# A change to a kernel

A Trainium2 kernel in raw Bass. Each change is traced through the code before it is run; then its result is given, and at the end why.

## The inputs

From the reference program:

~~~python
D_MODEL = 2048
BATCH = 1
SEQ = 512
DEPTH = 1
PLE_DIM = 256
D_CONV = D_MODEL // 2
CONV_K = 3
D_REC = D_MODEL // 2
HG_HEAD_DIM = 128
HG_HEADS = D_REC // HG_HEAD_DIM
HG_VDIM = D_REC // HG_HEADS
CHUNK = 64
EPS = 1e-6
LB_FLOOR = 1e-30
IN_SPLITS = [D_CONV, D_CONV, D_CONV, D_CONV,
             D_REC, D_REC, D_REC, D_REC,
             D_MODEL, D_MODEL]
IN_COLS = sum(IN_SPLITS)
ATTN_WIDTH = D_MODEL // 2
HEAD_DIM_ATTN = 128
N_HEADS_ATTN = ATTN_WIDTH // HEAD_DIM_ATTN
DILATION_PATTERNS = ((128, 1), (512, 4), (2048, 16))
RET_WIDTH = D_MODEL // 2
N_HEADS_RET = 4
RET_V_DIM = RET_WIDTH // N_HEADS_RET
RET_QK_DIM = RET_V_DIM // 2
RET_CHUNK = 128
MIX_WIDTH = ATTN_WIDTH + RET_WIDTH
IN_SPLIT_SIZES = (ATTN_WIDTH, ATTN_WIDTH, ATTN_WIDTH, ATTN_WIDTH,
                  N_HEADS_RET * RET_QK_DIM, N_HEADS_RET * RET_QK_DIM, RET_WIDTH, RET_WIDTH)
IN_PROJ_WIDTH = sum(IN_SPLIT_SIZES)
NORM_EPS = 1e-6
MASK_VALUE = -1e30
_drawn_inputs = setup_inputs
def setup_inputs(seed=0):
    out = dict(first_inputs(seed))
    for name, value in second_inputs(seed + 1).items():
        if name != "x":
            out[name + "_2"] = value
    return out
def setup_inputs(seed=0):
    import zlib
    import numpy as np
    out = dict(_drawn_inputs(seed))
    spreads = {}
    factors = {'norm_mix_g': 3.964,
     'hg_norm_g': 8.0,
     'ple_norm_g': 8.0,
     'final_norm_g': 2.703,
     'norm_gain_2': 8.0,
     'b_ada_2': 3.572,
     'final_gain_2': 2.844}
    for name, (base, spread) in spreads.items():
        noise = np.random.default_rng([zlib.crc32(name.encode()), seed]).standard_normal(out[name].shape)
        drawn = base * np.exp(spread * noise) if base else spread * noise
        out[name] = __import__('jax').numpy.asarray(drawn.astype(out[name].dtype))
    for name, factor in factors.items():
        out[name] = (out[name] * factor).astype(out[name].dtype)
    return out
~~~

## The kernel

This version passes the check below. Parts that the changes do not touch are left out, as marked.

~~~python
from collections import deque
import numpy as np
import concourse.bass as bass
from concourse import mybir
F32 = mybir.dt.float32
F32R = mybir.dt.float32r
F16 = mybir.dt.float16
U16 = mybir.dt.uint16
ALU = mybir.AluOpType
ACT = mybir.ActivationFunctionType
S = 512
D = 2048
EPS = 1e-6
# ... lines 14 to 29 left out
class Signal:
    def __init__(self, nc, name, by=1):
        self.sem, self.by, self.n, self.at = nc.alloc_semaphore(name), by, 0, {}
    def step(self, *events):
        self.n += self.by
        for e in events:
            assert e not in self.at, e
            self.at[e] = self.n
        return self.by
# ... lines 39 to 41 left out
    def wait_ge(self, signal, value):
        if self.met.get(signal, 0) < value:
            self.e.wait_ge(signal.sem, value)
            self.met[signal] = value
# ... lines 46 to 79 left out
def idle(n):
    for _ in range(n):
        yield
class Turns:
    def __init__(self):
        self.chores, self.specials, self.pace, self.owed = deque(), deque(), 1.0, 0.0
# ... lines 86 to 149 left out
EARLY, LATE = slice(0, 384), slice(384, 512)
# ... lines 151 to 164 left out
def build(nc, xT, pT, vec, logits, cst, masks, ident, w_in, w_a, w_b, w_o, w_gate, w_proj,
# ... lines 166 to 168 left out
    T, A, V, G, Y = (Engine(e) for e in (nc.tensor, nc.scalar, nc.vector, nc.gpsimd, nc.sync))
    base = 16512
    def sb(name, shape, dt, at):
        return nc.alloc_sbuf_tensor_at(name, [128] + shape, dt, offset=base + at)
# ... lines 173 to 179 left out
    ONES = ONES_R[:, :].bitcast(F32)
# ... lines 181 to 183 left out
    VV = sb("V", [NVEC], F32, C0 + 3072)
# ... lines 185 to 187 left out
    W0 = C0 + 3680 + 4 * NVEC
# ... lines 189 to 202 left out
    def vcol(name, j):
        a, w = VEC[name]
        assert j < w
        return VV[:, a + j:a + j + 1]
# ... lines 207 to 209 left out
    bank = [nc.alloc_psum_tensor(f"bank{i}", [128, 512], F32) for i in range(8)]
    dense = Signal(nc, "dense_matmuls")
    side = Signal(nc, "side_matmuls")
# ... lines 213 to 225 left out
    stored = Signal(nc, "out_stored", 16)
# ... lines 227 to 232 left out
    turned = [Signal(nc, f"probabilities_turned{u}", 16) for u in range(2)]
    age = list(range(8))
    held = {b: None for b in range(8)}
    banks = {}
# ... lines 237 to 243 left out
    def special_bank(key, by, event):
        b = take(1, NDENSE, 8)[0]
        banks[key] = b
        was, held[b] = held[b], (by, event)
        return bank[b], was
# ... lines 249 to 251 left out
    def pe_dense(name, xh, xl, ready, swap=False, kmap=None, fed=False, cols=slice(0, 512)):
        nk = NK[name]
        mine = take(4, 0, NDENSE)
        banks[name] = mine
# ... lines 256 to 258 left out
        for k in range(nk):
# ... lines 260 to 267 left out
            for q, i, parts in work:
# ... lines 269 to 277 left out
                for j in parts:
# ... lines 279 to 289 left out
                    ins = nc.tensor.matmul(bank[b][:, cols], l, r[:, cols], start=first, stop=final)
                    done = [(name, i)] * (j == 2 and q == nk - 1)
                    done += [("unit", n)] * (j == 2 and k % 2 == 1 and (q, i) == work[-1][:2])
                    if done:
                        ins.then_inc(dense.sem, dense.step(*done))
# ... lines 295 to 363 left out
    def load_unit():
# ... lines 365 to 367 left out
        if m >= NRAW:
            Y.wait_ge(lo, (yield lo, m - NRAW))
            if 0 <= m - NRAW - FIRST["qr", 0] < 8:
                Y.wait_ge(dve, (yield dve, ("bq", 2 * (m - NRAW - FIRST["qr", 0]) + 1)))
# ... lines 372 to 382 left out
    def ones_sum(out, src, event=None, start=True, stop=True):
        ins = nc.tensor.matmul(out[:, :], ONES, src, start=start, stop=stop)
        if event:
            ins.then_inc(side.sem, side.step(event))
# ... lines 387 to 390 left out
    def rsqrt_act(key, m, y):
        A.use(LNEXP)
        A.wait_ge(dve, (yield dve, (key, "m")))
        nc.scalar.activation(y, m, ACT.Ln).then_inc(act.sem, act.step((key, "ln")))
        A.wait_ge(act, (yield act, (key, "ln")))
        nc.scalar.activation(y, y, ACT.Exp, scale=-0.5).then_inc(act.sem, act.step((key, "y")))
# ... lines 397 to 399 left out
    def mean_dve(key, scale, m, eps=EPS):
        V.wait_ge(side, (yield side, (key, "sum")))
# ... lines 402 to 426 left out
    VN = sb("VN", [4, 512], F32, W0 + 24576)
# ... lines 428 to 435 left out
    AT = sb("AT", [512], F32, W0 + 86272)
    KT = sb("KT", [3, 128], F32, W0 + 88320)
    ST = sb("ST", [3, 128], F32, W0 + 89856)
# ... lines 439 to 441 left out
    ATD = AT[:, :].rearrange("p (c x) -> p c x", x=128)
    CH = [slice(128 * c, 128 * c + 128) for c in range(4)]
# ... lines 444 to 516 left out
    def norm0_pe():
        b, was = special_bank("r0", dve, ("r0", "m"))
# ... lines 519 to 523 left out
    def bound_act():
# ... lines 525 to 528 left out
        nc.scalar.activation(L1P, OML, ACT.Ln).then_inc(act.sem, act.step("lb_l1p"))
        A.wait_ge(dve, (yield dve, "lb_scaled"))
        nc.scalar.activation(A8, T8, ACT.Ln).then_inc(act.sem, act.step("lb_ln"))
# ... lines 532 to 553 left out
    def forget_act(half):
# ... lines 555 to 583 left out
        for i in range(4):
            A.wait_ge(act, (yield act, ("f_exp", half, i)))
            nc.scalar.activation(FT[i], FT[i], ACT.Ln, bias=1.0).then_inc(act.sem, act.step(("f_ln", half, i)))
# ... lines 587 to 609 left out
    def forget_dve(half):
# ... lines 611 to 617 left out
        for i in range(4):
            V.wait_ge(dense, (yield dense, (("fl", half), i)))
# ... lines 620 to 653 left out
    QUERIES = XX[:, 1]
    BEFORE_END, AFTER_START = slice(0, 384), slice(128, 512)
    def late(t, lev):
        h = 1 << (lev - 1)
        return t.rearrange("p (n x) -> p n x", x=2 * h)[:, :, h:]
    def hgrn_pe(i, hh):
        half = hh // 4
        kk, q = KK[:, i], Q[:, i]
        def product_bank(levels):
            b, was = special_bank(("prod", hh, levels[0]), dve, ("take", hh, levels[-1]))
            for lev in levels:
                banks["prod", hh, lev] = banks["prod", hh, levels[0]]
            if was:
                T.wait_ge(was[0], (yield was))
# ... lines 668 to 678 left out
        def within_tiles(lev, b, at):
            h = 1 << (lev - 1)
            T.wait_ge(dve, (yield dve, ("xl", hh, lev)))
            for n in range(16):
# ... lines 683 to 685 left out
                ins = nc.tensor.matmul(b[y:y + 32, c].rearrange("p (n x) -> p n x", x=h), t,
# ... lines 687 to 695 left out
        def across_halves(b):
            T.wait_ge(dve, (yield dve, ("xl", hh, 7)))
            x = level_rows(7)
            for n in range(8):
                c, p = n // 2, n % 2
                ins = tile_product(b, 64 * (c % 2) + 32 * p, 64 + 64 * (c // 2),
                                   x[:, 64 * n - 32 * p:64 * n - 32 * p + 32], x[:, 128 * c + 64:128 * c + 128])
            return ins
        def chunk_sums(b):
# ... lines 705 to 708 left out
            for c in range(3):
                ins = nc.tensor.matmul(b[:, CH[c]], KT[:, c], VN[:, c, 128 * i:128 * i + 128], start=True, stop=True)
            ins.then_inc(side.sem, side.step(("sums", hh)))
# ... lines 712 to 716 left out
        ins = yield from within_tiles(3, b, 256)
        ins.then_inc(side.sem, side.step(("prod", hh, 3)))
# ... lines 719 to 725 left out
        ins = yield from across_halves(b)
        ins.then_inc(side.sem, side.step(("prod", hh, 7)))
        yield
        yield from idle(3)
        b, was = special_bank(("sums", hh), dve, ("state", hh, 2))
        T.wait_ge(was[0], (yield was))
# ... lines 732 to 734 left out
        b, was = special_bank(("av", hh), dve, ("scaled", hh))
        T.wait_ge(was[0], (yield was))
# ... lines 737 to 739 left out
        for c in range(4):
            ins = nc.tensor.matmul(b[:, CH[c]], AT[:, CH[c]], VN[:, c, 128 * i:128 * i + 128],
                                   start=True, stop=c == 0)
            if c:
                ins = nc.tensor.matmul(b[:, CH[c]], QUERIES[:, CH[c]], ST[:, c - 1], start=False, stop=True)
            if c == 3:
                ins.then_inc(side.sem, side.step(("av", hh)))
# ... lines 747 to 799 left out
    def hgrn_dve(i, hh):
        half = hh // 4
        lf, kk, q, r = LF[:, i], KK[:, i], Q[:, i], RR[:, :]
        def take_diagonal():
# ... lines 804 to 810 left out
            for y in range(0, 128, 32):
# ... lines 812 to 814 left out
                ins = nc.vector.copy_predicated(ATD[rows, :, rows], msk, src)
            ins.then_inc(dve.sem, dve.step(("take", hh, 0)))
        def take_pairs():
# ... lines 818 to 820 left out
            for y in range(0, 128, 32):
# ... lines 822 to 824 left out
                ins = nc.vector.copy_predicated(ATD[rows, :, y + 1:y + 32:2], msk, src)
            ins.then_inc(dve.sem, dve.step(("take", hh, 1)))
# ... lines 827 to 835 left out
        def take_across(lev):
# ... lines 837 to 840 left out
            for odd in range(2):
                for p in range(2):
# ... lines 843 to 848 left out
                    ins = nc.vector.tensor_copy(dst, src)
            ins.then_inc(dve.sem, dve.step(("take", hh, lev)))
        for lev in range(1, 8):
# ... lines 852 to 869 left out
            else:
                X = level_rows(lev)
# ... lines 872 to 930 left out
        nc.vector.tensor_reduce(NO[:, 0], EE[:, 0].rearrange("p (c d) -> p c d", c=4), mybir.AxisListType.X, ALU.add
                                ).then_inc(dve.sem, dve.step((("hn", hh), "sum")))
        V.wait_ge(dve, (yield dve, (("hn", hh), "sum")))
# ... lines 934 to 977 left out
    def conv_dve(half):
        for i in range(4):
# ... lines 980 to 989 left out
            nc.vector.scalar_tensor_tensor(out=YA[:, j], in0=CGB[:, i, 2:514], scalar=vcol("conv", 16 + j),
# ... lines 991 to 994 left out
    def silu_act(name, tmp):
        for i in range(4):
            A.wait_ge(dense, (yield dense, (name, i)))
# ... lines 998 to 1004 left out
    def silu_dve(name, dst, ready=()):
        for i in range(4):
# ... lines 1007 to 1010 left out
            if name[0] == "og":
# ... lines 1012 to 1014 left out
                nc.vector.scalar_tensor_tensor(out=dst[i], in0=dst[i], scalar=vcol("hg_g", j), in1=TMP[:, i % 2],
# ... lines 1016 to 1043 left out
    def ada_sp():
        Y.wait_ge(xlo, (yield xlo, ("ya", 7)))
        Y.wait_ge(dve, (yield dve, ("silu", ("og", 1), 3)))
# ... lines 1047 to 1050 left out
        for n in range(192):
            q, t = divmod(n, 48)
            if n + 3 < 192:
                Y.wait_ge(dve, (yield dve, ("ada", n)))
# ... lines 1055 to 1106 left out
    BQ = sb("BQ", [512], F32, W0 + 98688)
# ... lines 1108 to 1113 left out
    def load_xt(i):
        Y.wait_ge(xlo, (yield xlo, ("m", 4 * i + 3)))
        nc.sync.dma_start(XT[:, 4 * i:4 * i + 4], xv[:, 4 * i:4 * i + 4]
                          ).then_inc(ld[f"xt{i}"].sem, ld[f"xt{i}"].step(0))
    def feed_g_act():
        for k in range(16):
            A.wait_ge(dve, (yield dve, ("gn", k)))
            A.wait_ge(dense, (yield dense, (("wo", 3), 3)))
            nc.scalar.activation(XH[:, k], GT[:, k % 4], ACT.Copy, scale=vcol("ple_g", k)
                                 ).then_inc(xhi.sem, xhi.step(("g", k)))
            yield
    def feed_g_dve():
        for k in range(17):
            if k < 16:
                V.wait_ge(dve, (yield dve, ("r_ple", "r")))
                if k < 4:
                    V.wait_ge(side, (yield side, ("r_ple", "sum")))
# ... lines 1131 to 1135 left out
            if k > 0:
                V.wait_ge(xhi, (yield xhi, ("g", k - 1)))
                nc.vector.scalar_tensor_tensor(
                    out=XL[:, k - 1], in0=GT[:, (k - 1) % 4], scalar=vcol("ple_g", k - 1),
# ... lines 1140 to 1142 left out
    def feed_xg_act():
        A.wait_ge(dve, (yield dve, "gf"))
        for k in range(16):
            A.wait_ge(dve, (yield dve, ("x2", k)))
            A.wait_ge(dense, (yield dense, ("unit", FIRST["gate", 3] + k // 2)))
            nc.scalar.activation(XH[:, k], X1[:, k], ACT.Copy, scale=GF[:, k:k + 1]
# ... lines 1149 to 1158 left out
    def feed_h2_act():
        A.wait_ge(dve, (yield dve, "mod"))
        for k in range(16):
            A.wait_ge(dve, (yield dve, ("h2n", k)))
            A.wait_ge(dense, (yield dense, ("unit", FIRST["qr", 0] + k // 2)))
            nc.scalar.activation(XH[:, k], GT[:, k % 4], ACT.Identity, bias=MOD[:, k:k + 1]
# ... lines 1165 to 1194 left out
    def spill_dve():
        V.wait_ge(dve, (yield dve, ("r_1", "r")))
        V.wait_ge(pool, (yield pool, ("acc2", 11)))
        for k in range(16):
            V.wait_ge(dve, (yield dve, ("h2n", min(k + 1, 15))))
            nc.vector.scalar_tensor_tensor(out=X1[:, k], in0=X1[:, k], scalar=vcol("fin_g", k), in1=R1,
                                           op0=ALU.mult, op1=ALU.mult).then_inc(dve.sem, dve.step(("x3", k)))
            yield
    def spill_sp():
        for k in range(16):
            if k % 4 == 3:
                Y.wait_ge(dve, (yield dve, ("x3", k)))
                nc.sync.dma_start(x3_dram[:, k - 3:k + 1], X1[:, k - 3:k + 1]
                                  ).then_inc(spilled.sem, spilled.step(k))
            if k == 15:
                Y.wait_ge(dve, (yield dve, "mod"))
# ... lines 1211 to 1214 left out
    YY = sb("Y", [16, 512], F32, W0 + 32768)
# ... lines 1216 to 1224 left out
    KR = [sb("KR0", [4, 512], F32R, W0 + 16384), sb("KR1", [4, 512], F32R, W0)]
    VAR = [sb("VR0", [4, 512], F32R, W0 + 24576), sb("VR1", [4, 512], F32R, W0 + 8192)]
    TR = sb("TR", [4, 512], F32R, W0 + 81408)
# ... lines 1228 to 1287 left out
    def retention_pe(r, left):
        for c in range(4):
            if c == 0:
                yield
            b, was = special_bank(("rs", r, c), dve, ("rp", r, c))
            T.wait_ge(was[0], (yield was))
# ... lines 1294 to 1299 left out
        for u in range(2):
            b, was = special_bank(("rv", r, u), act, ("ry", r, u))
            T.wait_ge(was[0], (yield was))
            T.wait_ge(act, (yield act, ("rvh", r, u)))
            T.wait_ge(dve, (yield dve, ("rvl", r, u)))
            for c in range(4):
                T.wait_ge(act, (yield act, ("rph", r, c)))
                T.wait_ge(dve, (yield dve, ("rpl", r, c)))
                ins = three(b[:, :], TR[:, 2 + u, 128 * c:128 * c + 128],
                            VR[:, c, 256 * r + 128 * u:256 * r + 128 * u + 128],
                            prob_high("r", r)[:, c], PL2[:, c], start=c == 0, stop=c == 3)
                if c == 3:
                    ins.then_inc(side.sem, side.step(("rv", r, u)))
            yield
        yield
        b, was = special_bank(("rn", r), dve, (("rn", r), "m"))
        T.wait_ge(was[0], (yield was))
        T.wait_ge(act, (yield act, ("rsqh", r)))
        T.wait_ge(dve, (yield dve, ("rsql", r)))
        ones_sum2(b, TQ[:, 1], TQ[:, 0], (("rn", r), "sum"))
# ... lines 1320 to 1322 left out
    def retention_act(r, left):
# ... lines 1324 to 1331 left out
        nc.scalar.activation(TB[:, :], CT[:, 0], ACT.Exp, scale=LG[:, r:r + 1]
                             ).then_inc(act.sem, act.step(("rex", r)))
        nc.scalar.activation(TP, CT[:, 1], ACT.Exp, scale=LG[:, 4 + r:5 + r]
# ... lines 1335 to 1347 left out
        for u in range(2):
# ... lines 1349 to 1353 left out
            nc.scalar.activation(TN[:, u], YY[:, 8 + 2 * r + u], ACT.Square
# ... lines 1355 to 1415 left out
    def attention_pe(h, left):
        half, j = h // 4, h % 4
        def scores(i):
            b, was = special_bank(("as", h, i), dve, ("amax", h, i))
            T.wait_ge(was[0], (yield was))
# ... lines 1421 to 1432 left out
        yield from idle(4)
    def values_pe(h):
        half, j = h // 4, h % 4
        b, was = special_bank(("av", 8 + h), act, ("ay", h))
        T.wait_ge(was[0], (yield was))
# ... lines 1438 to 1441 left out
        for c in range(4):
            ins = three(b[:, :], KR[half][:, j, 128 * c:128 * c + 128],
                        VAR[half][:, c, 128 * j:128 * j + 128], prob_high("h", h)[:, c], PL2[:, c],
                        start=c == 0, stop=c == 3)
            if c == 3:
                ins.then_inc(side.sem, side.step(("ao", h)))
    def last_values_pe(left):
        yield from idle(3)
# ... lines 1450 to 1452 left out
    def attention_act(h, left):
        def soft(i):
# ... lines 1455 to 1457 left out
            nc.scalar.activation(PP[:, i % 2], PP[:, i % 2], ACT.Exp, bias=st[:, 1:2]
# ... lines 1459 to 1462 left out
        for i in range(4):
# ... lines 1464 to 1475 left out
            nc.scalar.activation(PP[:, i % 2], PP[:, i % 2], ACT.Copy, scale=st[:, 3:4]
# ... lines 1477 to 1485 left out
        yield from idle(2)
    def turned_act(h, u):
        A.wait_ge(turned[u], (yield turned[u], (h, u)))
# ... lines 1489 to 1499 left out
    def last_values_act(left):
        yield from turned_act(7, 1)
        yield from idle(4)
# ... lines 1503 to 1505 left out
    def attention_dve(h, left):
# ... lines 1507 to 1528 left out
        def turn(i):
            u = i // 2
            V.wait_ge(act, (yield act, ("an", h, i)))
            if h:
                V.wait_ge(turned[u], (yield turned[u], (h - 1, u)))
# ... lines 1534 to 1588 left out
    def attention_sp(h):
        for u in range(2):
            yield from idle(3 if u else 5)
            Y.wait_ge(dve, (yield dve, ("atr", h, 2 * u)))
            Y.wait_ge(dve, (yield dve, ("atr", h, 2 * u + 1)))
            Y.wait_ge(side, (yield side, ("ao", h - 1) if h else ("rv", 3, 1)))
            for sj in range(4):
                for ti in range(4):
                    nc.sync.dma_start(PTQ[32 * sj:32 * sj + 32, ti:16:4, 64 * u:64 * u + 64],
                                      ZT[h // 4][u][32 * ti:32 * ti + 32, sj:16:4].rearrange("p c t x -> p c (t x)")
                                      ).then_inc(turned[u].sem, turned[u].step(*([(h, u)] if sj == ti == 3 else [])))
            yield
        yield from idle(2)
    TZ = sb("TZ", [4, 512], F32, W0 + 81408)
    X3 = sb("X3", [16, 512], F32, W0)
    A2 = sb("A2", [512], F32, W0 + 73728)
# ... lines 1605 to 1611 stand in the diff
    ZBASE = (8, 12, 0, 4)
    def y_made(k):
        return (dve, ("y", k)) if k >= 8 else (act, ("ay", k))
    def z_rest_dve(zb):
        for i in range(4):
            V.wait_ge(act, (yield act, ("zsig", zb + i)))
            V.wait_ge(ev_d, (yield ev_d, (("z", zb), i)))
# ... lines 1619 to 1621 left out
    def feed_y_act():
        for k in KORDER:
            A.wait_ge(dve, (yield dve, ("gated", k)))
            A.wait_ge(dense, (yield dense, ("unit", FIRST["z", 4] + k // 2)))
# ... lines 1626 to 1634 left out
    def pe():
        shared[0] = True
        turns = pe_turns
# ... lines 1638 to 1657 left out
        turns.specials.append(idle(8))
# ... lines 1659 to 1663 left out
        for g in range(4):
            yield from pe_dense(("gb", g), XH, XL, "h")
            if g == 3:
# ... lines 1667 to 1669 left out
                turns.specials.append(idle(16))
# ... lines 1671 to 1673 left out
        for g in range(4):
            yield from pe_dense(("proj", g), PH, PL, "p")
            if g == 0:
                b, was = special_bank("r_ple", dve, ("r_ple", "m"))
                T.wait_ge(was[0], (yield was))
                T.wait_ge(pool, (yield pool, ("acc1", 15)))
                ones_sum(b, AC[:, 0], ("r_ple", "sum"))
                turns.specials.append(idle(16))
# ... lines 1682 to 1708 left out
                yield from turns.finish(turns.specials)
        shared[0] = True
        for b in (7, 6):
            age.remove(b)
            age.insert(2, b)
# ... lines 1714 to 1720 stand in the diff
    def second_norm_pe():
        yield from idle(5)
        keys = ("r_12", "r_1", "bias")
        taken = [special_bank(key, dve, "bias" if key == "bias" else (key, "m")) for key in keys]
        for n, key in enumerate(keys):
            age.remove(banks[key])
            age.insert(n, banks[key])
        for n, key in enumerate(keys[:2]):
            b, was = taken[n]
            T.wait_ge(was[0], (yield was))
            T.wait_ge(dve, (yield dve, ("acc2", 15, 0)))
            T.wait_ge(dve, (yield dve, "acc12"))
            ones_sum(b, AC[:, 1 - n], (key, "sum"))
        yield
        yield from idle(8)
        b, was = taken[2]
        T.wait_ge(was[0], (yield was))
        T.wait_ge(dve, (yield dve, ("bq", 15)))
        for i in range(4):
            t = slice(128 * i, 128 * i + 128)
            ins = nc.tensor.matmul(b[:, t], BQ[:, t], ONES, start=True, stop=True)
        ins.then_inc(side.sem, side.step("bias"))
        yield
    def late_dense_pe():
        b, was = special_bank("late", dve, ("o1", 3))
        T.wait_ge(was[0], (yield was))
        for q in range(16):
            kk, m = KORDER[q], FIRST["out", 3] + q // 2
            wh, wl = high_of(m)[:, q % 2], low_of(m)[:, q % 2]
            nc.tensor.matmul(b[:, :], XH[:, kk, LATE], wh, start=q == 0, stop=False)
            nc.tensor.matmul(b[:, :], XL[:, kk, LATE], wh, start=False, stop=False)
            ins = nc.tensor.matmul(b[:, :], XH[:, kk, LATE], wl, start=False, stop=q == 15)
            if q == 15:
                ins.then_inc(dense.sem, dense.step("late"))
            yield from pe_turns.after_step()
    def early_norm_pe():
        b, was = special_bank("r_out", dve, ("r_out", "m"))
        T.wait_ge(was[0], (yield was))
        T.wait_ge(dve, (yield dve, "acc3_15"))
        nc.tensor.matmul(b[:, EARLY], ONES, A2[:, EARLY], start=True, stop=True
                         ).then_inc(side.sem, side.step(("r_out", "sum")))
        T.wait_ge(ld["x3_3"], (yield ld["x3_3"], 0))
        T.wait_ge(ld["idn"], (yield ld["idn"], 0))
        for i in range(4):
            nc.tensor.matmul(bank[banks["late"]][:, CH[i]], X3[:, 12 + i, LATE], IDN[:, :], start=False, stop=False)
        b, was = special_bank("c_out", dve, "e0")
        T.wait_ge(was[0], (yield was))
        T.wait_ge(pool, (yield pool, ("acc3", 11)))
        nc.tensor.matmul(b[:, 0:1], A2[:, LATE], ONES[:, 0:1], start=True, stop=True
                         ).then_inc(side.sem, side.step("c_out"))
    def late_norm_pe():
# ... lines 1772 to 1778 stand in the diff
            ins.then_inc(side.sem, side.step(("turned", g)))
    def act_program():
        turns = act_turns
        A.use(LNEXP)
        nc.scalar.dma_start(VV[:, :], vec).then_inc(ld["vec"].sem, ld["vec"].step(0))
# ... lines 1784 to 1786 left out
        for half in range(2):
# ... lines 1788 to 1795 left out
            for i in range(4):
                A.wait_ge(dense, (yield dense, (("q", half), i)))
# ... lines 1798 to 1805 left out
            for i in range(4):
                A.wait_ge(dense, (yield dense, (("iv", half), i)))
# ... lines 1808 to 1812 left out
            for i in range(4):
                A.wait_ge(dense, (yield dense, (("cg", half), i)))
# ... lines 1815 to 1827 left out
        for g in range(4):
# ... lines 1829 to 1832 left out
            for i in range(4):
                A.wait_ge(dense, (yield dense, (("ga", g), i)))
# ... lines 1835 to 1839 left out
        o_feed = Feed(split_act("o", YH, O, O_MADE, (dense, (("wa", 3), 3))))
        for g in range(4):
# ... lines 1842 to 1844 left out
            for i in range(4):
                A.wait_ge(dense, (yield dense, (("gb", g), i)))
# ... lines 1847 to 1853 left out
            if g == 3:
                yield from turns.finish(turns.specials)
                turns.pace = 1.0
                m_feed = Feed(split_act("m", XH, M, M_MADE, (dense, (("gb", 3), 3))))
# ... lines 1858 to 1860 left out
        for g in range(4):
            yield from act_dense(("wo", g), None if g else m_feed)
            if g == 0:
                A.wait_ge(ld["p"], (yield ld["p"], 0))
                A.wait_ge(xlo, (yield xlo, ("o", 7)))
                A.wait_ge(dense, (yield dense, (("wb", 3), 3)))
                for k in range(2):
                    nc.scalar.copy(PH[:, k], PR[:, k]).then_inc(xhi.sem, xhi.step(("p", k)))
            for i in range(4):
# ... lines 1870 to 1880 left out
                nc.scalar.activation(dst, X1[:, j], ACT.Square).then_inc(act.sem, act.step(("sq1", j)))
        for g in range(4):
            yield from act_dense(("proj", g))
            for i in range(4):
                j = 4 * g + i
                A.wait_ge(dense, (yield dense, (("proj", g), i)))
# ... lines 1887 to 1892 left out
        for g in range(4):
            if g == 3:
                turns.specials.append(idle(2))
                turns.specials.append(rows_of(xg_feed["act"], 12))
            yield from act_dense(("gate", g), g_feed["act"])
            for i in range(4):
                A.wait_ge(dense, (yield dense, (("gate", g), i)))
# ... lines 1900 to 1911 left out
            for i in range(4):
                A.wait_ge(dve, (yield dve, ("x2", 12 + i)))
                for u in range(2):
                    if i > 1:
                        A.wait_ge(dve, (yield dve, ("acc2", 10 + i, u)))
                    nc.scalar.activation(SQ2[:, 2 + 2 * u + i % 2], X1[:, 12 + i], ACT.Square,
                                         scale=vcol("fin_g", 12 + i) if u else 1.0
# ... lines 1919 to 1922 left out
        A.wait_ge(dve, (yield dve, "bias"))
        for i in range(4):
            A.wait_ge(ev_d, (yield ev_d, (("qr", 0), i)))
            nc.scalar.activation(YY[:, 8 + 2 * i], YY[:, 8 + 2 * i], ACT.Identity, bias=BV[:, i:i + 1]
                                 ).then_inc(act.sem, act.step(("q_r", i)))
        yield from act_dense(("kr", 0), h2_feed["act"])
        for i in range(4):
            A.wait_ge(dense, (yield dense, (("kr", 0), i)))
            nc.scalar.activation(YY[:, 9 + 2 * i], bank[banks["kr", 0][i]][:, :], ACT.Copy, scale=SCALE
# ... lines 1932 to 1936 left out
        nc.scalar.activation(L8, L8, ACT.Exp, scale=-1.0).then_inc(act.sem, act.step("lg1"))
        A.wait_ge(act, (yield act, "lg1"))
        nc.scalar.activation(L8, L8, ACT.Ln, bias=1.0).then_inc(act.sem, act.step("lg2"))
        for half in range(2):
            yield from act_dense(("vr", half))
            A.wait_ge(spilled, (yield spilled, 15))
            for i in range(4):
                A.wait_ge(dense, (yield dense, (("vr", half), i)))
# ... lines 1945 to 1950 left out
        for half in range(2):
            K, Vt = (KB, VB) if half else (KA0, VA0)
            yield from act_dense(("qa", half))
            for i in range(4):
                A.wait_ge(dense, (yield dense, (("qa", half), i)))
                nc.scalar.activation(YY[:, 4 * half + i], bank[banks["qa", half][i]][:, :], ACT.Copy, scale=SCALE
# ... lines 1957 to 1959 left out
            for name, dst in (("ka", K), ("va", Vt)):
                yield from act_dense((name, half))
                A.wait_ge(side, (yield side, ("rv", 3 if half else 1, 1)))
                for i in range(4):
                    if half and name == "va" and i == 2:
                        A.wait_ge(turned[1], (yield turned[1], (3, 1)))
                    A.wait_ge(dense, (yield dense, ((name, half), i)))
# ... lines 1967 to 1971 left out
        for zb in ZBASE:
            if zb == 4:
                turns.chores.append(idle(5))
# ... lines 1975 to 1983 left out
            for i in range(4):
                A.wait_ge(dense, (yield dense, (("z", zb), i)))
# ... lines 1986 to 1990 left out
            if zb != 4:
                turns.chores.append(idle(4))
        for g in range(3):
# ... lines 1994 to 1997 left out
            for i in range(4):
# ... lines 1999 to 2002 left out
                nc.scalar.activation(G2[:, i] if j else A2[:, :], X3[:, j], ACT.Square
                                     ).then_inc(act.sem, act.step(("sq3", j)))
                A.wait_ge(act, (yield act, ("sq3", j)))
                nc.scalar.activation(X3[:, j], X3[:, j], ACT.Copy, scale=vcol("fg2", j)
# ... lines 2007 to 2009 left out
        for i in range(4):
            A.wait_ge(ev_d, (yield ev_d, (("out", 3), i)))
            A.wait_ge(pool, (yield pool, ("acc3", 8 + i)))
            nc.scalar.activation(G2[:, i, EARLY], X3[:, 12 + i, EARLY], ACT.Square
# ... lines 2014 to 2016 left out
    def squares_act(g):
        for j in range(4 * g, 4 * g + 4):
            A.wait_ge(dve, (yield dve, ("x2", j)))
            for u in range(2):
                scale = vcol("fin_g", j) if u else 1.0
                if j == 0:
                    A.wait_ge(side, (yield side, ("r_ple", "sum")))
                    dst = AC[:, u]
                else:
                    A.wait_ge(dense, (yield dense, (("proj", 3), 3)))
                    if j > 1:
                        A.wait_ge(pool, (yield pool, ("acc2u", u, j - 1)))
                    dst = SQ2[:, u]
                nc.scalar.activation(dst, X1[:, j], ACT.Square, scale=scale
                                     ).then_inc(act.sem, act.step(("sq2u", u, j)))
# ... lines 2032 to 2054 stand in the diff
    def root_steps(key, m, y, t):
        V.wait_ge(act, (yield act, (key, "y")))
        nc.vector.tensor_tensor(t, y, y, ALU.mult).then_inc(dve.sem, dve.step((key, "t0")))
        V.wait_ge(dve, (yield dve, (key, "t0")))
        nc.vector.scalar_tensor_tensor(out=t, in0=t, scalar=-0.5, in1=m, op0=ALU.mult, op1=ALU.mult
                                       ).then_inc(dve.sem, dve.step((key, "t")))
# ... lines 2061 to 2064 left out
    def last_norms_dve():
        V.wait_ge(pool, (yield pool, ("acc3h", 1)))
        for j in (14, 15):
            V.wait_ge(act, (yield act, ("sq3", j)))
            if j == 15:
                V.wait_ge(dve, (yield dve, "acc3_14"))
# ... lines 2071 to 2087 stand in the diff
        for k in range(12, 16):
            nc.vector.scalar_tensor_tensor(
# ... lines 2090 to 2116 stand in the diff
        yield from idle(2)
        for n in (14, 16):
            yield from xg_feed["act"].upto(n)
            yield
        yield from idle(2)
        yield from rsqrt_act("r_12", NN[:, 0], R12)
# ... lines 2123 to 2127 left out
    def second_norm_dve():
# ... lines 2129 to 2141 left out
        nc.vector.scalar_tensor_tensor(out=AC[:, 1], in0=AC[:, 0], scalar=EPS, in1=AC[:, 1], op0=ALU.mult, op1=ALU.add
# ... lines 2143 to 2146 left out
        yield from idle(2)
        yield from mean_dve("r_12", 1.0 / D, NN[:, 0], eps=EPS * EPS)
        yield from mean_dve("r_1", 1.0 / D, AC[:, 0])
# ... lines 2150 to 2156 left out
        V.wait_ge(side, (yield side, "bias"))
        nc.vector.tensor_copy(BV, bank[banks["bias"]][:, :].rearrange("p (i t) -> p i t", i=4)[:, :, 0]
                              ).then_inc(dve.sem, dve.step("bias"))
        yield
    def dve_program():
        turns = dve_turns
# ... lines 2163 to 2165 left out
        turns.specials.append(start_part("dve", bound_dve(),
                                         rsqrt_dve("r0", 1.0 / D, SC[:, 3], R0[:, :], SC[:, 4])))
        yield from dve_dense(("fl", 0), raw_feed["dve"], 1)
        yield from turns.finish(turns.specials)
        for half in range(2):
# ... lines 2171 to 2187 left out
            for i in range(4):
                V.wait_ge(dense, (yield dense, (("xa", half), i)))
# ... lines 2190 to 2197 left out
            for i in range(4):
                j = 4 * half + i
                V.wait_ge(dense, (yield dense, (("bg", half), i)))
# ... lines 2201 to 2212 left out
        for g in range(4):
# ... lines 2214 to 2218 left out
            for i in range(4):
                V.wait_ge(dense, (yield dense, (("wa", g), i)))
# ... lines 2221 to 2224 left out
        for g in range(4):
# ... lines 2226 to 2234 left out
            for i in range(4):
                j = 4 * g + i
                V.wait_ge(dense, (yield dense, (("wb", g), i)))
# ... lines 2238 to 2244 left out
        for g in range(4):
# ... lines 2246 to 2251 left out
            for i in range(4):
                j = 4 * g + i
                V.wait_ge(dense, (yield dense, (("wo", g), i)))
# ... lines 2255 to 2257 left out
        for g in range(4):
            yield from dve_dense(("proj", g))
            if g == 0:
                yield from rsqrt_dve("r_ple", 1.0 / D, NN[:, 0], NN[:, 1], NN[:, 2])
# ... lines 2262 to 2268 left out
        for g in range(4):
            if g == 3:
                turns.specials.append(idle(2))
# ... lines 2272 to 2288 left out
        for i in range(4):
            V.wait_ge(dense, (yield dense, (("qr", 0), i)))
            nc.vector.tensor_tensor(YY[:, 8 + 2 * i], bank[banks["qr", 0][i]][:, :], R12, ALU.mult
                                    ).then_inc(ev_d.sem, ev_d.step((("qr", 0), i)))
        turns.specials.append(idle(4))
# ... lines 2294 to 2314 left out
        for zb in ZBASE:
            if zb == 4:
                turns.chores.append(idle(5))
# ... lines 2318 to 2333 left out
        for g in range(4):
            yield from dve_dense(("out", g), y_feed["dve"])
            for i in range(4):
                j = 4 * g + i
                V.wait_ge(dense, (yield dense, (("out", g), i)))
                V.wait_ge(ld[f"x3_{g}"], (yield ld[f"x3_{g}"], 0))
                if g < 3:
                    ins = nc.vector.scalar_tensor_tensor(
                        out=X3[:, j], in0=bank[banks["out", g][i]][:, :], scalar=MOD[:, 32 + j:33 + j],
                        in1=X3[:, j], op0=ALU.mult, op1=ALU.add)
                else:
                    ins = nc.vector.tensor_tensor(X3[:, j, EARLY], X3[:, j, EARLY], bank[banks["out", g][i]][:, EARLY],
                                                  ALU.add)
                ins.then_inc(ev_d.sem, ev_d.step((("out", g), i)))
        yield from turns.finish(turns.specials)
        yield from to_end(last_norms_dve())
    def pool_program():
        G.wait_ge(dense, (yield dense, (("fl", 0), 3)))
# ... lines 2352 to 2377 left out
        G.wait_ge(spilled, (yield spilled, 15))
        G.wait_ge(xlo, (yield xlo, ("h2", 15)))
        nc.gpsimd.dma_start(CT[:, :, :], cst[:, 0:2 * TOEP].rearrange("p (a b) -> p a b", a=2)
                            ).then_inc(ld["cst"].sem, ld["cst"].step("first"))
        nc.gpsimd.dma_start(CM[:, :, :], cst[:, 2 * TOEP:].rearrange("p (a b) -> p a b", a=3)
# ... lines 2383 to 2389 stand in the diff
        for i in range(2):
            G.wait_ge(act, (yield act, ("sq3", 12 + i)))
            G.wait_ge(pool, (yield pool, ("acc3h", i - 1) if i else ("acc3", 11)))
            nc.gpsimd.tensor_tensor(A2[:, EARLY], A2[:, EARLY], G2[:, i, EARLY], ALU.add
                                    ).then_inc(pool.sem, pool.step(("acc3h", i)))
    def sp():
        turns = sp_turns
# ... lines 2397 to 2424 left out
        turns.specials.append(idle(8))
# ... lines 2426 to 2437 left out
        Y.wait_ge(dense, (yield dense, (("wb", 3), 3)))
        yield from load_xt(0)
        yield from load_xt(1)
        def load_rest():
            yield from idle(5)
            yield from load_xt(2)
            yield from idle(4)
# ... lines 2445 to 2448 left out
        Y.wait_ge(xlo, (yield xlo, ("o", 7)))
# ... lines 2450 to 2457 left out
        turns.specials.append(idle(6))
# ... lines 2459 to 2470 left out
        Y.wait_ge(side, (yield side, ("ao", 7)))
        Y.wait_ge(spilled, (yield spilled, 15))
        for i in range(4):
            nc.sync.dma_start(X3[:, 4 * i:4 * i + 4], x3_dram[:, 4 * i:4 * i + 4]
                              ).then_inc(ld[f"x3_{i}"].sem, ld[f"x3_{i}"].step(0))
        Y.wait_ge(gate_row, (yield gate_row, 0))
# ... lines 2477 to 2484 left out
        Y.wait_ge(stored, stored.n)
        Y.wait_ge(spilled, spilled.n)
    write_out({"pe": pe(), "act": act_program(), "dve": dve_program(), "pool": pool_program(), "sp": sp()})
    assert made == {"hi": len(UNITS), "lo": len(UNITS), "load": len(UNITS)}, made
def constants():
    d = np.arange(TOEP)[None, :] - 384 - np.arange(128)[:, None]
    n = abs(d)
    count = (n <= 64).astype(int) + ((n <= 256) & (n % 4 == 0)) + ((n <= 1024) & (n % 16 == 0))
    cst = np.concatenate([np.maximum(d, 0), np.maximum(-d, 0), d >= 0, d <= 0, count], 1).astype(np.float16)
    s, t = np.arange(128)[:, None], np.arange(128)[None, :]
# ... lines 2495 to 2498 left out
    return cst, np.concatenate(masks, 1).astype(np.uint16), np.eye(128, dtype=np.float32)
def kernel(**inputs):
    import concourse.bacc as bacc
    from concourse.bass_utils import run_bass_kernel_spmd
    i = {k: np.asarray(v) for k, v in inputs.items()}
    def cols(v):
        return np.ascontiguousarray(v.reshape(-1, 128).T)
    vec = np.concatenate([cols(i[n]) for n in (
        "norm_mix_g", "conv_w", "lb_param", "hg_norm_g", "ple_norm_g", "final_norm_g",
        "norm_gain_2", "b_ada_2", "final_gain_2")], 1)
    logits = np.concatenate([i["ret_decay_logit_f_2"].reshape(1, 4), i["ret_decay_logit_b_2"].reshape(1, 4)], 1)
    cst, masks, ident = constants()
    arrays = {
        "xT": np.ascontiguousarray(i["x"][0].T), "pT": np.ascontiguousarray(i["p"][0, 0].T),
        "vec": vec, "logits": logits, "cst": cst, "masks": masks, "ident": ident,
        "w_in": i["w_in"][0], "w_a": i["w_a_out"][0], "w_b": i["w_b_out"][0], "w_o": i["w_o"][0],
        "w_gate": i["w_ple_gate"][0], "w_proj": i["w_ple_proj"][0], "w_ada": i["w_ada_2"][0].reshape(4, 512, 48, 128).transpose(0, 2, 3, 1).reshape(192, 128, 512),
        "crow": i["c_2"].reshape(1, D), "fg2row": i["final_gain_2"][1536:].reshape(1, 512),
        "w_in2": i["w_in_2"][0], "w_out2": i["w_out_2"][0],
    }
    arrays = {f"in_{k}": np.ascontiguousarray(v) for k, v in arrays.items()}
    nc = bacc.Bacc("TRN2", target_bir_lowering=False, num_devices=1)
    args = {k[3:]: nc.dram_tensor(k, v.shape, mybir.dt.from_np(v.dtype), kind="ExternalInput").ap()
            for k, v in arrays.items()}
    out = nc.dram_tensor("out", (S * D,), F32, kind="ExternalOutput").ap()
    build(nc, out=out, **args)
    r = run_bass_kernel_spmd(nc, [arrays], core_ids=[0])
    early, late = np.split(r.results[0]["out"], [384 * D])
    return np.concatenate([early.reshape(D, 384).T, late.reshape(128, D)], 0)[None]
~~~

## The check

Each version is built for the chip and then run in the instruction-level simulator with its race detector on. The run must end, and the outputs must be finite and agree with the reference within bounds. A version can fail by a data race, a semaphore race, a deadlock, NaN or inf, wrong values, a read of memory that it has not written, or a refusal by the build. The simulator fills memory that was never written with NaN and refuses most reads of bytes that still belong to an earlier tile.

## Change 1, to the kernel above

~~~diff
--- before.py
+++ after.py
@@ -1605,7 +1605,7 @@
     G2 = sb("G2", [4, 512], F32, W0 + 75776)
     N2 = sb("N2", [3, 512], F32, W0 + 83968)
     OT = sb("OT", [2048], F32, 0)
-    S3, MC, YC, TC, E0 = (N2[:, i, 384 + j:385 + j] for i, j in ((0, 0), (0, 1), (1, 0), (2, 0), (2, 1)))
+    S3, MC, YC, TC, E0, EPS1 = (N2[:, i, 384 + j:385 + j] for i, j in ((0, 0), (0, 1), (1, 0), (2, 0), (2, 1), (0, 2)))
     ov = out[0:384 * D].rearrange("(k p s) -> p k s", p=128, s=384)
     ot = out[384 * D:].rearrange("(t r) -> t r", t=128)
     ZNEXT = {8: 12, 12: 0, 0: 4}
@@ -1714,7 +1714,7 @@
         for g in range(3):
             yield from pe_dense(("out", g), XH, XL, "y", kmap=KORDER, fed=True)
         yield from pe_dense(("out", 3), XH, XL, "y", kmap=KORDER, fed=True, cols=EARLY)
-        turns.specials.append(idle(3))
+        turns.specials.append(idle(2))
         turns.specials.append(early_norm_pe())
         yield from late_dense_pe()
         yield from late_norm_pe()
@@ -1772,7 +1772,7 @@
         for g in range(3):
             for k in range(4 * g, 4 * g + 4):
                 T.wait_ge(act, (yield act, ("x4", k)))
-            b, was = special_bank(("turned", g), dve if g == 2 else act, ("o1", g))
+            b, was = special_bank(("turned", g), act, ("o1", g))
             T.wait_ge(was[0], (yield was))
             for n in range(4):
                 ins = nc.tensor.transpose(b[:, CH[n]], X3[:, 4 * g + n, LATE], IDN[:, :])
@@ -2032,23 +2032,26 @@
             yield
             yield
     def early_norm_act():
-        A.wait_ge(dve, (yield dve, ("r_out", "m")))
-        nc.scalar.activation(N2[:, 1, EARLY], N2[:, 0, EARLY], ACT.Ln).then_inc(act.sem, act.step(("r_out", "ln")))
+        A.wait_ge(pool, (yield pool, "eps"))
+        A.wait_ge(side, (yield side, ("r_out", "sum")))
+        nc.scalar.activation(N2[:, 1, EARLY], bank[banks["r_out"]][:, EARLY], ACT.Ln, bias=EPS1, scale=1.0 / D
+                             ).then_inc(act.sem, act.step(("r_out", "ln")))
         A.wait_ge(act, (yield act, ("r_out", "ln")))
         nc.scalar.activation(N2[:, 1, EARLY], N2[:, 1, EARLY], ACT.Exp, scale=-0.5
                              ).then_inc(act.sem, act.step(("r_out", "y")))
     def late_norm_act():
         A.wait_ge(dense, (yield dense, "late"))
         A.wait_ge(pool, (yield pool, ("acc3h", 0)))
-        nc.scalar.activation(G2[:, 0], bank[banks["late"]][:, :], ACT.Square).then_inc(act.sem, act.step("sq_late"))
+        nc.scalar.activation(G2[:, 0], bank[banks["late"]][:, :], ACT.Square, accum_out=S3
+                             ).then_inc(act.sem, act.step("s3"))
         A.wait_ge(dve, (yield dve, "e0"))
-        A.wait_ge(dve, (yield dve, "s3"))
+        A.wait_ge(act, (yield act, "s3"))
         nc.scalar.activation(YC, S3, ACT.Ln, bias=E0, scale=1.0 / D).then_inc(act.sem, act.step(("c_out", "ln")))
         A.wait_ge(act, (yield act, ("c_out", "ln")))
         nc.scalar.activation(YC, YC, ACT.Exp, scale=-0.5).then_inc(act.sem, act.step(("c_out", "y")))
         A.wait_ge(lo, (yield lo, LASTU[-1]))
         A.wait_ge(dve, (yield dve, ("c_out", "r")))
-        for g in range(2):
+        for g in range(3):
             A.wait_ge(side, (yield side, ("turned", g)))
             nc.scalar.activation(OT[:, 512 * g:512 * g + 512], bank[banks["turned", g]][:, :], ACT.Copy, scale=YC
                                  ).then_inc(act.sem, act.step(("o1", g)))
@@ -2071,17 +2074,17 @@
             nc.vector.tensor_tensor(A2[:, EARLY], A2[:, EARLY], G2[:, j - 12, EARLY], ALU.add
                                     ).then_inc(dve.sem, dve.step(f"acc3_{j}"))
         m, y, t = (N2[:, i, EARLY] for i in range(3))
-        V.wait_ge(side, (yield side, ("r_out", "sum")))
+        V.wait_ge(act, (yield act, ("r_out", "ln")))
         nc.vector.tensor_scalar(m, bank[banks["r_out"]][:, EARLY], 1.0 / D, EPS, ALU.mult, ALU.add
                                 ).then_inc(dve.sem, dve.step(("r_out", "m")))
         yield from root_steps("r_out", m, y, t)
-        for k in range(0, 12, 2):
-            for i in range(2):
+        for k, n in ((0, 1), (1, 1), (2, 2), (4, 2), (6, 2), (8, 2), (10, 2)):
+            for i in range(n):
                 V.wait_ge(act, (yield act, ("x4", k + i)))
-            nc.vector.tensor_tensor(X3[:, k:k + 2, EARLY], X3[:, k:k + 2, EARLY],
-                                    y.unsqueeze(1).broadcast_to([128, 2, 384]), ALU.mult
+            nc.vector.tensor_tensor(X3[:, k:k + n, EARLY], X3[:, k:k + n, EARLY],
+                                    y.unsqueeze(1).broadcast_to([128, n, 384]), ALU.mult
                                     ).then_inc(dve.sem, dve.step(("out", k)))
-            if k == 0:
+            if k == 1:
                 V.wait_ge(side, (yield side, "c_out"))
                 nc.vector.tensor_scalar(E0, bank[banks["c_out"]][:, 0:1], 1.0 / D, EPS, ALU.mult, ALU.add
                                         ).then_inc(dve.sem, dve.step("e0"))
@@ -2090,27 +2093,21 @@
                 out=X3[:, k, EARLY], in0=X3[:, k, EARLY], scalar=vcol("fg2", k), in1=y, op0=ALU.mult,
                 op1=ALU.mult).then_inc(dve.sem, dve.step(("out", k)))
             if k == 13:
-                V.wait_ge(act, (yield act, "sq_late"))
-                nc.vector.tensor_reduce(S3, G2[:, 0], axis=mybir.AxisListType.X, op=ALU.add
-                                        ).then_inc(dve.sem, dve.step("s3"))
-                V.wait_ge(dve, (yield dve, "s3"))
+                V.wait_ge(act, (yield act, "s3"))
                 nc.vector.scalar_tensor_tensor(out=MC, in0=S3, scalar=1.0 / D, in1=E0, op0=ALU.mult, op1=ALU.add
                                                ).then_inc(dve.sem, dve.step(("c_out", "m")))
             if k == 14:
                 V.wait_ge(dve, (yield dve, ("c_out", "m")))
                 yield from root_steps("c_out", MC, YC, TC)
-        V.wait_ge(side, (yield side, ("turned", 2)))
-        nc.vector.tensor_scalar(OT[:, 1024:1536], bank[banks["turned", 2]][:, :], YC, None, ALU.mult
-                                ).then_inc(dve.sem, dve.step(("o1", 2)))
         V.wait_ge(ld["gain"], (yield ld["gain"], 0))
         nc.vector.scalar_tensor_tensor(out=OT[:, 1536:2048], in0=bank[banks["late"]][:, :], scalar=YC, in1=GN[:, :],
                                        op0=ALU.mult, op1=ALU.mult).then_inc(dve.sem, dve.step(("o1", 3)))
     def last_stores_sp():
-        for k, n in ((0, 2), (2, 2), (4, 2), (6, 2), (8, 2), (10, 2), (12, 2), (14, 1), (15, 1)):
+        for k, n in ((0, 1), (1, 1), (2, 2), (4, 2), (6, 2), (8, 2), (10, 2), (12, 2), (14, 1), (15, 1)):
             Y.wait_ge(dve, (yield dve, ("out", 13 if k == 12 else k)))
             nc.sync.dma_start(ov[:, k:k + n], X3[:, k:k + n, EARLY]).then_inc(stored.sem, stored.step(("early", k)))
-        for g in (0, 2, 1, 3):
-            Y.wait_ge(dve if g > 1 else act, (yield dve if g > 1 else act, ("o1", g)))
+        for g in (0, 1, 3, 2):
+            Y.wait_ge(dve if g == 3 else act, (yield dve if g == 3 else act, ("o1", g)))
             nc.sync.dma_start(ot[:, 512 * g:512 * g + 512], OT[:, 512 * g:512 * g + 512]
                               ).then_inc(stored.sem, stored.step(("late", g)))
     def second_norm_act():
@@ -2383,7 +2380,9 @@
                             ).then_inc(ld["cst"].sem, ld["cst"].step(0))
         for j in range(1, 12):
             G.wait_ge(act, (yield act, ("sq3", j)))
-            if j > 1:
+            if j == 1:
+                nc.gpsimd.memset(EPS1, EPS).then_inc(pool.sem, pool.step("eps"))
+            else:
                 G.wait_ge(pool, (yield pool, ("acc3", j - 1)))
             nc.gpsimd.tensor_tensor(A2[:, :], A2[:, :], G2[:, j % 4], ALU.add
                                     ).then_inc(pool.sem, pool.step(("acc3", j)))
~~~

### Trace

1. The diff, in order.
 - Names: `EPS1 = N2[:, 0, 386:387]` joins S3, MC, YC, TC and E0.
 - `pe`: `idle(3)` before `early_norm_pe` becomes `idle(2)`.
 - `late_norm_pe`: bank ("turned", 2) is now released by `act`.
 - `early_norm_act`: Ln reads bank r_out directly, with bias EPS1 and scale 1/D.
 - `late_norm_act`: Square gets `accum_out=S3` and event "s3"; the output loop runs over three g.
 - `last_norms_dve`: m waits for the ACT Ln; the multiply loop is split into (0,1), (1,1), (2,2) and so on; E0 is made at k == 1; the reduce into S3 and its two waits go; the copy of turned 2 goes.
 - `last_stores_sp`: a new list and order.
 - Pool: memset of EPS1 at j == 1.

2. Are the EPS1 bytes free? N2 starts at W0+83968, so EPS1 is at W0+83968+1544 = W0+85512. TZ starts at W0+81408, and 85512−81408 = 4104, which is row 2, column 2 of TZ. The memset follows `G.wait_ge(act, ("sq3", 1))`. ACT reaches that square after group ("out", 0), whose matmuls need every y fed, and `feed_y_act` waits for `("gated", k)`. The z work in TZ is therefore behind it. In N2, m uses columns 0 to 383, S3 384, MC 385, so nothing overlaps 386. `A.wait_ge(pool, "eps")` stands before the Ln. A GpSimd memset of an SBUF fp32 column is legal.

3. Does Ln collide with the VectorE read of the same bank? ACT waits for `(side, ("r_out","sum"))`, reads bank r_out, and increments ("r_out","ln"). VectorE does `V.wait_ge(act, ("r_out","ln"))` before `tensor_scalar` on that bank. The two reads are serial. The bank is released at dve ("r_out","m"), which comes after both.

4. Formerly "m" reached `root_steps` through ACT's Ln. Is m still ordered before its read? In `root_steps`, VectorE waits for act ("r_out","y"), issues t = y*y with event "t0", then waits for dve "t0". That count is above the one for "m" on the same semaphore, so m has landed before `in1=m` is read. This closes.

5. PE side. `late_dense_pe` takes the bank and issues q = 0 with `start=True` before its first `after_step`, so two idle turns instead of three still put the IDN matmuls (`start=False`) after the start. The T waits there (acc3_15, x3_3, idn, acc3 11, and those on the banks' former holders) do not need "late". No cycle appears.

6. The split loop. Trips: k=0 n=1 waits x4 0; k=1 n=1 waits x4 1 and then makes E0; k=2 n=2 waits x4 2 and 3; the last, k=10, waits x4 10 and 11. Events ("out",0), 1, 2, 4, 6, 8, 10 are each stepped once, and 12 to 15 follow. The SP list asks for 0, 1, 2, 4, 6, 8, 10, 13, 14, 15, all of which exist. Shapes [128, 1, 384] agree on both sides.

7. Output copies. ACT now makes ("o1", 0), 1 and 2, VectorE makes ("o1", 3). SP waits on dve only for g == 3. `special_bank(("turned", 2), act, ...)` matches. YC is final for ACT through the wait on ("c_out","r"). Turned 2 and late are different live banks, so ACT and VectorE may read them together.

8. S3. Square writes G2[:, 0] after pool ("acc3h", 0), the last GpSimd read of that row. S3 comes from the accumulator output; the event is "s3", and ACT does `A.wait_ge(act, "s3")` before the Ln with S3 as input. `A.wait_ge(dve, "e0")` precedes that Ln too. ACT's own reads are covered.

9. The removed block carried waits: `V.wait_ge(act, "sq_late")` and `V.wait_ge(dve, "s3")`. What did the second one order? The next instruction is `scalar_tensor_tensor(out=MC, in0=S3, scalar=1.0 / D, in1=E0, ...)`. It reads E0 as well as S3. E0 is written by VectorE itself at "e0". The old dve "s3" count lay above "e0", so that wait covered both operands. The new wait is `V.wait_ge(act, "s3")` alone.

10. Does act "s3" imply "e0"? In `late_norm_act` the order is: wait dense "late", wait pool ("acc3h", 0), issue Square with "s3", and only then `A.wait_ge(dve, "e0")`. Square does not depend on e0. Dense "late" comes from `late_dense_pe`; `early_norm_pe` takes c_out with release event "e0" but itself waits only on that bank's former holder. Nothing before "late" awaits e0, and GpSimd acc3h 0 comes earlier still.

11. Is there another VectorE wait between the E0 write and the MC read? After k == 1: k = 2, 4, 6, 8, 10 wait on act ("x4", ...), produced by ACT's group loop without an e0 dependency. Then k = 12 and k = 13 issue with no wait, as the consecutive hunk lines show. Next is act "s3". The first later wait on dve is `V.wait_ge(dve, ("c_out","m"))` at k == 14, after the MC instruction. So the write of N2[:, 2, 385] and its read by MC lack any semaphore edge.

12. Could distance make this harmless? Seven VectorE instructions lie between. The Trainium skill, in "VectorE: DVE Perf Modes", says the drain does not make a same-engine read-after-write safe, and that in measurements a semaphore or one intervening op removes the stale read. On silicon the value would thus probably be right. The check, however, uses a race detector, and the printed kernel orders its own reads by waits at a distance too: ("c_out","m") is awaited at k == 14 although the k = 14 multiply stands between. How the detector treats seven ops between is not printed.

13. Weighing. Banks, banks' release events, EPS1, m, the stores and the queue order all close. The one unclosed access is MC's read of E0, which lost its only covering wait with the reduce. It holds on every schedule, since no edge exists at all. If the detector demands an edge for same-engine dependences, as the code's habit suggests, this is reported first; numeric values would otherwise be correct. The forecast is a data race on N2's E0 column.

Verdict before the run: it fails with a data race (chance of passing: 23 in 100).

### Result

The version failed with a data race.

~~~text
RaceCondition: Single-core race (core 0)
READ(N2_142) without proper synchronization with prior op WRITE(N2_142) which is DVE instruction #2233, but this READ is only synchronized with DVE instructions through #2230.
Prior Instruction I-22675 : DVE TensorScalarPtr wait:S[side_matmuls]>=107 out=[dt.float32@N2_142_set+1409:[[1536, 128], [1, 1]]] in=[dt.float32@bank6_set:[[512, 128], [1, 1]], 0.00048828125, 0.000001] op0=AluOpType.mult reverse0=False op1=AluOpType.add reverse1=False apply_transpose=False is_tensor_scalar_addr=False is_scalar_tensor_tensor=False is_tensor_tensor_scan=False negate_second_output=False  update:S[dve_work]++1
Current Instruction I-22684 : DVE TensorScalarPtr wait:S[act_work]>=545 out=[dt.float32@N2_142_set+385:[[1536, 128], [1, 1]]] in=[dt.float32@N2_142_set+384:[[1536, 128], [1, 1]], 0.00048828125, dt.float32@N2_142_set+1409:[[1536, 128], [1, 1]]] op0=AluOpType.mult reverse0=False op1=AluOpType.add reverse1=False apply_transpose=False is_tensor_scalar_addr=False is_scalar_tensor_tensor=True is_tensor_tensor_scan=False negate_second_output=False  update:S[dve_work]++1
~~~

## Trying a fix

Steps 9 to 11 found it: DVE #2233 writes E0 (N2 offset 1409 = 2·512 + 385), and the MC instruction reads it with only act_work>=545 awaited, DVE being synchronized through #2230. A repair must supply a VectorE wait on dve "e0" before MC.

~~~diff
--- before.py
+++ after.py
@@ -2094,4 +2094,5 @@
                 op1=ALU.mult).then_inc(dve.sem, dve.step(("out", k)))
             if k == 13:
+                V.wait_ge(dve, (yield dve, "e0"))
                 V.wait_ge(act, (yield act, "s3"))
                 nc.vector.scalar_tensor_tensor(out=MC, in0=S3, scalar=1.0 / D, in1=E0, op0=ALU.mult, op1=ALU.add
~~~

The new wait orders the E0 write before MC's read; "e0" is stepped at k == 1, earlier in the same VectorE program, so no cycle can form and no count moves. The removed wait on ("turned", 2) could hide a second fault at ("o1", 3), but act "s3" follows dense "late", whose matmuls used the last weights, and c_out follows the IDN matmuls. A pass is likely. Chance of passing: 88 in 100.

The patched version passed the check.

The run confirms that a VectorE wait on "e0" before MC closes the reported race and that the second fault weighed at ("o1", 3) did not show; the patched version was not run on a chip. The patch cures the fault and keeps every part of the change; VectorE waits only for its own earlier write. That the "late" matmuls use the last weights rests partly on left-out lines such as `LASTU`. The try's "must" is too strict: a wait ahead of MC for a later count of the same dve semaphore, such as ("out", 2), would also order the read after "e0".

## Why change 1 failed

The message shows the rule at work: the check asks for a wait or an explicit drain between a VectorE write and a VectorE read of it, even at a distance. Before the change, the dve "s3" wait supplied it, because the reduce stepped "s3" after "e0". The Trainium skill's VectorE page reports that one intervening VectorE op removed the stale read in measurements, so on a chip the read would probably be right even without the edge (not run).

The trace in hindsight. The forecast was right, and steps 9 to 11 decided it. The recount of seven instructions in step 12 holds: k = 2, 4, 6, 8, 10, then 12 and 13. One clause in step 10 is false: after taking c_out, `early_norm_pe` also waits for pool ("acc3", 11), not only for the bank's former holder. That wait does not depend on "e0", so the conclusion stands.

Step 12 left open how the detector treats seven instructions between write and read; the result settles that it asks for the edge at that distance too. The trace named no second fault, and the patched version, which adds the "e0" wait alone, showed none.

To carry over. When a wait is removed or replaced by one on another semaphore, list every operand of the later instructions that the old wait covered by its count, and check that each one still has an edge, here `E0` beside `S3`.
